# A change to a kernel

A Trainium2 kernel in Tile. Each change is traced through the code before it is run; then its result is given, and at the end why.

## The inputs

From the reference program:

~~~python
D_MODEL = 1024
BATCH = 1
SEQ = 1024
DEPTH = 1
D_FF = 2816
HEAD_DIM = 64
NSA_HEADS = 8
NSA_KV_GROUPS = 2
NSA_HPG = NSA_HEADS // NSA_KV_GROUPS
CMP_BLOCK = 32
CMP_STRIDE = 16
CMP_HIDDEN = 256
SEL_BLOCK = 64
SEL_TOP_N = 16
SEL_Q_BLOCK = 64
WINDOW = 512
WIN_Q_BLOCK = 128
FOX_HEADS = 8
FOX_Q_BLOCK = 128
MEM_LEN = 256
MEM_HEADS = 4
MEM_HEAD_DIM = D_MODEL // MEM_HEADS
NUM_BUCKETS = 32
MAX_DISTANCE = 128
RMS_EPS = 1e-6
NEG_INF = -1e30
FORCE_BONUS = 1e4
NSA_Q = NSA_HEADS * HEAD_DIM
NSA_KV = NSA_KV_GROUPS * HEAD_DIM
FOX_W = FOX_HEADS * HEAD_DIM
IN_SPLITS = (NSA_Q, NSA_KV, NSA_KV, NSA_KV, NSA_KV, NSA_KV, NSA_KV, 3 * NSA_HEADS,
             FOX_W, FOX_W, FOX_W, FOX_HEADS, D_MODEL, D_MODEL)
IN_WIDTH = NSA_Q + 6 * NSA_KV + 3 * NSA_HEADS + 3 * FOX_W + FOX_HEADS + 2 * D_MODEL
kernel_name = 'hybrid_nsa_fox_macaron'
~~~

The reference program's inputs, by name, type and shape:

~~~text
x: float32 [1, 1024, 1024]
mem: float32 [1, 256, 1024]
rel_bias_table: float32 [32, 8]
ffn1_norm: float32 [1, 1024]
ffn1_w_gate: float32 [1, 1024, 2816]
ffn1_w_up: float32 [1, 1024, 2816]
ffn1_w_down: float32 [1, 2816, 1024]
mix_norm: float32 [1, 1024]
mix_w_in: float32 [1, 1024, 4896]
mix_b_forget: float32 [1, 8]
cmp_pos_k: float32 [1, 32, 64]
cmp_pos_v: float32 [1, 32, 64]
cmp_k_w1: float32 [1, 2048, 256]
cmp_k_w2: float32 [1, 256, 64]
cmp_v_w1: float32 [1, 2048, 256]
cmp_v_w2: float32 [1, 256, 64]
w_up_nsa: float32 [1, 512, 1024]
w_up_fox: float32 [1, 512, 1024]
mix_w_out: float32 [1, 1024, 1024]
mem_q_norm: float32 [1, 1024]
mem_kv_norm: float32 [1, 1024]
mem_w_q: float32 [1, 1024, 1024]
mem_w_kv: float32 [1, 1024, 2048]
mem_w_o: float32 [1, 1024, 1024]
ffn2_norm: float32 [1, 1024]
ffn2_w_gate: float32 [1, 1024, 2816]
ffn2_w_up: float32 [1, 1024, 2816]
ffn2_w_down: float32 [1, 2816, 1024]
final_norm: float32 [1024]
~~~

## The kernel

This version passes the check below. Parts that the changes do not touch are left out, as marked.

~~~python
import math
from contextlib import ExitStack
import numpy as np
import concourse.bass as bass
import concourse.tile as tile
from concourse import mybir
from concourse.masks import make_identity
F32 = mybir.dt.float32
F32R = mybir.dt.float32r
BF16 = mybir.dt.bfloat16
AF = mybir.ActivationFunctionType
ALU = mybir.AluOpType
AX = mybir.AxisListType.X
PSUM = bass.MemoryType.PSUM
DRAM = bass.MemoryType.DRAM
P = 128
S = 1024
D = 1024
NT = S // P
KC = D // P
DFF = 2816
NFF = DFF // P
EPS = 1e-6
NEG = -1e30
_NORMS = ["ffn1_norm", "mix_norm", "mem_q_norm", "mem_kv_norm", "ffn2_norm", "final_norm"]
_OFF = dict(qn=0, kc=512, vc=640, ks=768, vs=896, kw=1024, vw=1152, g=1280, qf=1304, kf=1816,
            vf=2328, f=2840, ga=2848, gb=3872)
VW = 288
RVL = 384
def _pack(a):
    units, index = [], {}
    def add(key, u):
        u = u.reshape(P, -1)
        if u.shape[1] < 1024:
            u = np.concatenate([u, np.zeros((P, 1024 - u.shape[1]), np.float32)], 1)
        index[key] = len(units)
        units.append(u)
    def col(key, w, c0, n=P):
        add(key, w[:, c0:c0 + n].reshape(-1, P, n).transpose(1, 0, 2))
    def ffn(n):
        for c in range(NFF):
            col(("g" + n, c), a[f"ffn{n}_w_gate"][0], c * P)
            col(("u" + n, c), a[f"ffn{n}_w_up"][0], c * P)
            add(("d" + n, c), a[f"ffn{n}_w_down"][0][c * P:(c + 1) * P])
# ... lines 45 to 79 left out
def _bucket(n):
    nf = np.maximum(n, 1).astype(np.float32)
    large = 16 + (np.log(nf / np.float32(16)) / np.float32(math.log(8.0)) * np.float32(16)).astype(np.int32)
    return np.where(n < 16, n, np.minimum(large, 31))
def _constants():
    p, c = np.arange(P)[:, None], np.arange(P)[None, :]
    tri = np.where(c > p, -NEG, 0.0)
    win = np.where(c <= p, -NEG, 0.0)
    upper = np.where(p <= c, 1.0, 0.0)
    row = np.where(p >= 31, 1.0, 0.0)
    cst = np.concatenate([tri, win, upper, row], 1).astype(np.float32)
    dist = 255 - np.arange(RVL)
    hot = (np.arange(32)[:, None] == _bucket(dist)[None, :]) & (dist >= 0)[None, :]
    neg = np.broadcast_to(np.where(dist < 0, -NEG, 0.0), (8, RVL))
    return cst, hot.astype(np.float32), np.ascontiguousarray(neg, np.float32)
# ... lines 95 to 110 left out
class Filler:
    def __init__(self, blk, hT, mx, pp, gates):
        self.blk, self.hT, self.mx, self.pp = blk, hT, mx, pp
        self.gates, self.todo, self.cur = list(gates), [], None
        self.units = 0
        self.ready = {}
        self.stretch, self.extra = 1.1, 300.0
    def add(self, key, evac):
        self.todo.append((key, evac))
    def weight(self, key):
        if key not in self.ready:
            self.ready[key] = self.blk.weight(key)
        return self.ready[key]
    def upcoming(self):
        keys = [k for k, _ in self.todo] + self.gates
        return keys[0] if keys else None
    def chunk(self, key, evac):
        w = self.weight(key)
        del self.ready[key]
        for hf in range(2):
            ps = self.pp.tile([P, 512], F32, name="pj", tag="mm", bufs=1)
            for k in range(KC):
                if hf == 0 and k == 3 and self.upcoming():
                    self.weight(self.upcoming())
                for a, b in ((0, 0), (0, 1), (1, 0)):
                    self.blk.nc.tensor.matmul(ps, w[a][:, k * P:(k + 1) * P], self.hT[hf][b][:, k, :],
                                              start=k == 0 and a == b == 0, stop=k == KC - 1 and a == 1)
                    yield 216
            r = evac(hf, ps)
            yield None
            if r is not None:
                for _ in r:
                    yield None
    def gate_evac(self, key):
        name, c = key
        nc = self.blk.nc
        def evac(hf, ps):
            t = self.mx.tile([P, 512], F32, name="tg", tag="tg", bufs=1)
            nc.scalar.activation(t, ps, AF.Tanh, scale=0.5)
            nc.gpsimd.dma_start(self.blk.gd[name][c, :, hf * 512:hf * 512 + 512], t)
        return evac
    def begin(self, gates=True):
        if self.todo:
            key, evac = self.todo.pop(0)
        elif self.gates and gates:
            key = self.gates.pop(0)
            evac = self.gate_evac(key)
        else:
            return False
        self.cur = self.chunk(key, evac)
        return True
    def share(self, x, y, z):
        dve = act = pe = 0.0
        rows = lambda g: [n * P for n in g["nb"]]
        if x:
            for n in rows(x):
                dve += 1.04 * n + 70 + (200 if x["mask"] is not None else 0) + (135 if x["cmp"] else 0)
                pe += 2 * max(n, 256) / 2.4 + (110 if x["cmp"] else 0)
        if y:
            for n, on in zip(rows(y), y["on_act"]):
                act += 0.83 * n + 190 + (330 if y["cmp"] else 0)
                dve += 145 + (100 if y["cmp"] else 0)
                if on:
                    act += 0.83 * n + 150
                else:
                    dve += 0.52 * n + 65
        if z:
            for b0, n, k in z["banks"]:
                act += 0.83 * 256 * n + 55
                dve += 1.04 * 256 * n + 70
                pe += n * 428
            if z["last"]:
                dve += 400
                act += 264
        return max(0.0, max(dve, act) * self.stretch + self.extra - pe)
    def __call__(self, ns, gates=True):
        while ns > 0:
            if self.cur is None and not self.begin(gates):
                return
            try:
                v = next(self.cur)
            except StopIteration:
                self.cur = None
                continue
            if v is None:
                return
            ns -= v
    def finish(self, gates=False):
        while self.cur is not None or self.todo or (gates and self.gates):
            self(1e9, gates)
class Block:
    def __init__(self, ctx, tc, io, index, upto=99):
        self.ctx, self.tc, self.nc, self.io, self.index = ctx, tc, tc.nc, io, index
        self.upto = upto
        pool = lambda name, bufs, **k: ctx.enter_context(tc.tile_pool(name=name, bufs=bufs, **k))
        nc = self.nc
        self.const = pool("const", 1)
        self.ident = self.const.tile([P, P], F32, name="ident")
        make_identity(nc, self.ident)
        self.mhalf = self.const.tile([P, 1], F32, name="mhalf")
        nc.vector.memset(self.mhalf, -0.5)
        cst = self.const.tile([P, 3 * P + 1], F32, name="cst")
# ... lines 213 to 215 left out
        self.zeros = self.const.tile([P, P], F32, name="zeros")
        nc.vector.memset(self.zeros, 0.0)
        self.ones = self.const.tile([P, P], F32, name="ones")
        nc.vector.memset(self.ones, 1.0)
        self.wp = pool("wp", 3)
        self.hp = pool("hp", 2)
        self.dr = pool("dr", 1, space=DRAM)
    def weight(self, key, pool=None):
        nc = self.nc
        pool = pool or self.wp
        raw = self.wp.tile([P, 1024], F32, name="wraw", bufs=2)
        nc.sync.dma_start(raw, self.io["w"][self.index[key]])
        hi = pool.tile([P, 1024], F32R, name="whi")
        nc.scalar.copy(hi, raw)
        lo = pool.tile([P, 1024], F32R, name="wlo")
        nc.vector.tensor_sub(lo, raw, hi.bitcast(F32))
        return hi, lo
    def mm3(self, out, a, b, first, last):
        mm = self.nc.tensor.matmul
        mm(out, a[0], b[0], start=first, stop=False)
        mm(out, a[0], b[1], start=False, stop=False)
        mm(out, a[1], b[0], start=False, stop=last)
    def gain(self, name, pool):
        g = pool.tile([P, D], F32, name="gain", tag="gain", bufs=1)
        j = _NORMS.index(name)
        self.nc.gpsimd.dma_start(g, self.io["gains"][j:j + 1, :].to_broadcast([P, D]))
        return g
    def rms(self, x, g, out):
        nc = self.nc
        junk = self.sm.tile([P, D], BF16, name="junk", bufs=1)
        ss = self.sm.tile([P, 1], F32, name="ss")
        nc.scalar.activation(junk, x, AF.Square, scale=1.0 / math.sqrt(D), accum_out=ss)
        v = self.sm.tile([P, 1], F32, name="var")
        nc.gpsimd.tensor_scalar_add(v, ss, EPS)
        r = self.sm.tile([P, 1], F32, name="rstd")
        nc.gpsimd.tensor_tensor(r, v, self.mhalf, op=ALU.pow)
        nc.vector.scalar_tensor_tensor(out, x, r, g, op0=ALU.mult, op1=ALU.mult)
    def norm_T(self, x, g, hT, off, pp, tag):
        nc = self.nc
        xn = self.sm.tile([P, D], F32, name="xn", bufs=2)
        self.rms(x, g, xn)
        for j in range(KC // 4):
            ps = pp.tile([P, 4, P], F32, name="psT", tag=tag)
            for q in range(4):
                k = 4 * j + q
                self.tr(ps[:, q, :], xn[:, k * P:(k + 1) * P])
            hi = hT[0][:, 4 * j:4 * j + 4, off:off + P]
            nc.scalar.copy(hi, ps)
            nc.vector.tensor_sub(hT[1][:, 4 * j:4 * j + 4, off:off + P], ps, hi.bitcast(F32))
    def new_hT(self):
        return [[self.hp.tile([P, KC, 512], F32R, name=f"hT{s}") for s in ("hi", "lo")] for _ in range(2)]
    def tr(self, out, src):
        k = src.shape[0]
        self.nc.tensor.transpose(out, src, self.ident[0:k, 0:k])
    def proj_T(self, key, hT, pp, evac, tag="mm", bufs=None):
        w = self.weight(key)
        for hf in range(len(hT)):
            n = hT[hf][0].shape[2]
            ps = pp.tile([P, n], F32, name="pj", tag=tag, bufs=bufs)
            for k in range(KC):
                self.mm3(ps, [z[:, k * P:(k + 1) * P] for z in w], [z[:, k, :] for z in hT[hf]],
                         k == 0, k == KC - 1)
            evac(hf, ps)
    def split(self, src, hi, lo):
        self.nc.scalar.copy(hi, src)
        self.nc.vector.tensor_sub(lo, src, hi.bitcast(F32))
    def ffn(self, n, x, hT, done):
        nc, tc = self.nc, self.tc
        with tc.tile_pool(name="ffn" + n, bufs=3) as fp, \
                tc.tile_pool(name="ffnd" + n, bufs=2) as dp, \
                tc.tile_pool(name="ffnps" + n, bufs=4, space=PSUM) as pp:
            def up(c, ws, g, hf):
                pg = pp.tile([P, 512], F32, name="pg", tag="mm")
                pu = pp.tile([P, 512], F32, name="pu", tag="mm")
# ... lines 290 to 293 left out
                sil = fp.tile([P, 512], F32, name="sil")
                nc.scalar.activation(sil, pg, AF.Silu)
                gu = fp.tile([P, 512], F32, name="gu")
# ... lines 297 to 299 left out
            def down(t, gs, wd):
                for ch in range(2):
                    po = pp.tile([P, 512], F32, name="po", tag="acc")
                    for q in range(len(gs)):
                        self.mm3(po, [z[:, t * P:(t + 1) * P] for z in gs[q]],
                                 [z[:, ch * 512:ch * 512 + 512] for z in wd[q]],
                                 q == 0, q == len(gs) - 1)
                    xs = x[t][:, ch * 512:ch * 512 + 512]
                    nc.vector.scalar_tensor_tensor(xs, po, 0.5, xs, op0=ALU.mult, op1=ALU.add)
            for c0 in range(0, NFF, 2):
                group = (c0, c0 + 1)
                gs = [[fp.tile([P, S], F32R, name=f"g{s}", bufs=4) for s in ("hi", "lo")] for _ in group]
                if c0 + 2 < NFF:
# ... lines 313 to 317 left out
                    for t in range(NT):
                        down(t, gs, wd)
                else:
                    wd = None
                    for hf in range(2):
                        for c, g in zip(group, gs):
# ... lines 324 to 328 left out
    def memory_kv(self, load_x):
        nc, tc, io = self.nc, self.tc, self.io
        self.kd = self.dr.tile([8, P, 2, 256], F32, name="kd")
        self.vd = self.dr.tile([2, 2, P, 2, 512], F32, name="vd")
        with tc.tile_pool(name="mkv", bufs=2) as mp, tc.tile_pool(name="mkvps", bufs=4, space=PSUM) as pp:
            g = self.gain("mem_kv_norm", mp)
            mT = [mp.tile([P, KC, 256], F32R, name=f"mT{s}", bufs=1) for s in ("hi", "lo")]
            for t in range(2):
                m = mp.tile([P, D], F32, name="m")
                nc.sync.dma_start(m, io["mem"][t])
                self.norm_T(m, g, mT, t * P, pp, "T")
            for c in range(8):
                load_x(c)
                def evac(hf, ps):
                    kt = mp.tile([P, 2, 256], F32R, name="kt")
                    self.split(ps, kt[:, 0, :], kt[:, 1, :])
                    nc.gpsimd.dma_start(self.kd[c], kt.bitcast(F32))
                self.proj_T(("mk", c), [mT], pp, evac)
            for ch in range(2):
                pv = [pp.tile([P, 512], F32, name="pv", tag="mm") for _ in range(2)]
# ... lines 349 to 355 left out
                for t in range(2):
                    vt = mp.tile([P, 2, 512], F32R, name="vt")
                    self.split(pv[t], vt[:, 0, :], vt[:, 1, :])
                    nc.gpsimd.dma_start(self.vd[ch, t], vt.bitcast(F32))
    def compress(self, hT, mx):
        nc, tc, io = self.nc, self.tc, self.io
        kcc = [mx.tile([P, 64], F32, name=f"kcc_{g}") for g in range(2)]
        vcs = [mx.tile([64, P], F32R, name=f"vcs_{g}") for g in range(2)]
        with tc.tile_pool(name="cmp", bufs=1) as cp, tc.tile_pool(name="cmpps", bufs=1, space=PSUM) as pp:
            self.bias_rows(cp, pp)
            blocks = []
            for which in "kv":
                kc = cp.tile([P, 2, S], F32, name="kcraw", bufs=2)
                nc.vector.memset(kc[64:P, :, S - 1:S], 0.0)
                def evac(hf, ps):
                    for g in range(2):
                        src = ps[64 * g:64 * g + 64, :]
                        nc.scalar.copy(kc[0:64, g, hf * 512:hf * 512 + 512], src)
                        if hf == 0:
                            nc.scalar.copy(kc[64:P, g, 0:511], src[:, 1:512])
                        else:
                            nc.scalar.copy(kc[64:P, g, 511:1023], src)
                self.proj_T((which + "c", 0), hT, pp, evac, bufs=5)
                blocks.append(kc)
            for wi, which in enumerate("kv"):
                kc = blocks[wi]
                pos = cp.tile([P, 16], F32, name="pos", bufs=2)
                nc.gpsimd.dma_start(pos, io["pos"][wi])
                w2r = cp.tile([P, 2, 64], F32, name="w2r", bufs=2)
                nc.gpsimd.dma_start(w2r, io["w2"][wi])
                w2 = [cp.tile([P, 2, 64], F32R, name=f"w2{s}", bufs=2) for s in ("hi", "lo")]
                self.split(w2r, *w2)
                flat = cp.tile([P, 16, 2, 64], F32, name="flat")
# ... lines 389 to 395 left out
                fl = [cp.tile([P, 16, P], F32R, name=f"flat{s}") for s in ("hi", "lo")]
                self.split(flat.rearrange("p a g n -> p a (g n)"), *fl)
                ph = pp.tile([P, 256], F32, name="ph", tag="c", bufs=2)
# ... lines 399 to 404 left out
                v = cp.tile([P, 256], F32, name="gv")
                nc.scalar.copy(v, ph)
                u = cp.tile([P, 256], F32, name="gu")
# ... lines 408 to 412 left out
                pt = pp.tile([P, 2, P], F32, name="pt", tag="c", bufs=2)
                for q in range(2):
                    self.tr(pt[:, q, :], u[:, q * P:(q + 1) * P])
                ht = [cp.tile([P, 2, P], F32R, name=f"ht{s}") for s in ("hi", "lo")]
                nc.scalar.activation(ht[0], pt, AF.Copy, scale=0.5)
                nc.vector.scalar_tensor_tensor(ht[1], pt, 0.5, ht[0].bitcast(F32), op0=ALU.mult, op1=ALU.subtract)
                if which == "k":
                    po = pp.tile([64, P], F32, name="pk", tag="c", bufs=2)
# ... lines 421 to 426 left out
                else:
                    for g in range(2):
                        po = pp.tile([64, 64], F32, name="pvc", tag="c", bufs=2)
# ... lines 430 to 434 left out
        return kcc, vcs
    def gates(self, name, hT, tp, pp, chunks, tag="mm", bufs=None):
        nc = self.nc
        for c in chunks:
            def evac(hf, ps):
                t = tp.tile([P, 512], F32, name="tg", tag="tg", bufs=1)
                nc.scalar.activation(t, ps, AF.Tanh, scale=0.5)
                nc.gpsimd.dma_start(self.gd[name][c, :, hf * 512:hf * 512 + 512], t)
            self.proj_T((name, c), hT, pp, evac, tag, bufs)
    def bias_rows(self, mx, pp):
        nc, io = self.nc, self.io
        hot = mx.tile([32, RVL], F32, name="hot")
        nc.gpsimd.dma_start(hot, io["hot"])
        neg = mx.tile([8, RVL], F32, name="neg")
        nc.gpsimd.dma_start(neg, io["neg"])
        tb = mx.tile([32, 8], F32, name="tb")
        nc.gpsimd.dma_start(tb, io["tbl"])
        last = mx.tile([32, 8], F32, name="last")
        nc.gpsimd.dma_start(last, io["tbl"][31:32, :].to_broadcast([32, 8]))
        nc.vector.tensor_sub(tb, last, tb)
        ps = pp.tile([8, RVL], F32, name="pr", tag="c", bufs=2)
        nc.tensor.matmul(ps, tb, hot, start=True, stop=True)
        nc.vector.tensor_add(neg, ps, neg)
        row = self.dr.tile([1, 8 * RVL], F32, name="rvrow")
        nc.gpsimd.dma_start(row.rearrange("o (h u) -> (o h) u", u=RVL), neg)
        self.rv = self.dr.tile([P, 8 * RVL], F32, name="rv")
        nc.gpsimd.dma_start(self.rv, row.to_broadcast([P, 8 * RVL]))
    def bias_tile(self, c, mx):
        nc = self.nc
        bs = [mx.tile([P, S], F32, name="bias", tag="b", bufs=2) for _ in range(2)]
        e = mx.tile([P, 2, P], F32, name="be", bufs=1)
        nc.gpsimd.memset(e[:, :, 0:47], 0.0)
        nc.gpsimd.memset(e[:, :, 63:128], -NEG)
        for h, b in enumerate(bs):
            nc.gpsimd.memset(b[:, 0:768], 0.0)
            at = (2 * c + h) * RVL + 127
            src = self.rv[0:1, at:at + 1]
            nc.gpsimd.dma_start(b[:, 768:], bass.AP(tensor=src.tensor, offset=src.offset,
                                                    ap=[[8 * RVL - 1, P], [1, 256]]))
            nc.gpsimd.tensor_copy(e[:, h, 47:63], b[:, 783:1024:16])
        return bs, e
    def evac_q(self, Q, hi_at):
        nc = self.nc
        def evac(hf, ps):
            sl = slice(hf * 512, hf * 512 + 512)
            for e in range(2):
                h0 = hi_at[e]
                src, hi = ps[64 * e:64 * e + 64, :], Q[e][h0:h0 + 64, sl]
                nc.scalar.activation(hi, src, AF.Copy, scale=-0.125)
                nc.vector.scalar_tensor_tensor(Q[e][64 - h0:128 - h0, sl], src, -0.125, hi.bitcast(F32),
                                               op0=ALU.mult, op1=ALU.subtract)
        return evac
    def evac_k(self, K1, K2):
        nc = self.nc
        def evac(hf, ps):
            sl = slice(hf * 512, hf * 512 + 512)
            for e in range(2):
                src = ps[64 * e:64 * e + 64, :]
                nc.scalar.copy(K1[e][0:64, sl], src)
                nc.scalar.copy(K1[e][64:P, sl], src)
                nc.vector.tensor_sub(K2[64 * e:64 * e + 64, sl], src, K1[e][64 * e:64 * e + 64, sl].bitcast(F32))
        return evac
    def evac_v(self, V, mx, pp):
        nc = self.nc
        def evac(hf, ps):
            vt = mx.tile([P, 512], F32, name="vt", tag="tg", bufs=1)
            nc.scalar.copy(vt, ps)
            yield
            pt = pp.tile([P, 4, 2, 64], F32, name="pvt", tag="T", bufs=2)
            for q in range(4):
                self.tr(pt[:, q].rearrange("p h d -> p (h d)"), vt[:, q * P:(q + 1) * P])
            for e in range(2):
                v = V[e][:, 4 * hf:4 * hf + 4, :]
                self.split(pt[:, :, e, :], v[:, :, 0:64], v[:, :, 64:P])
        return evac
    def g_scores(self, g, e, ps_s):
        mm = self.nc.tensor.matmul
        i, r, k0, nb = g["i"][e], g["r"], g["k0"], g["nb"][e]
        ps = ps_s.tile([P, S], F32, name="s")
        if nb <= 4:
            off, pieces = 0, [(0, 0, max(2, nb))]
        else:
            a = min(4, nb - 2)
            off = (4 - a) * P
            pieces = [(off, 0, a), (512, a, nb - a)]
        Q = g["Q"][e]
        q = Q[:, i * P:(i + 1) * P]
        q1 = Q[r:r + 64, i * P:(i + 1) * P]
        for at, b, n in pieces:
            ks = slice((k0 + b) * P, (k0 + b + n) * P)
            out = ps[:, at:at + n * P]
            mm(out, q, g["K1"][:, ks], start=True, stop=False)
            mm(out, q1, g["K2"][r:r + 64, ks], start=False, stop=True)
        if g["cmp"]:
            mm(ps[:, 896:960], q.bitcast(F32), g["cmp"][0], start=True, stop=True)
        g["s"][e] = (ps, off)
    def ttr_min(self, out, a, b, acc):
        self.nc.vector.tensor_tensor_reduce(out=out, in0=a, in1=b, op0=ALU.add, op1=ALU.min,
                                            scale=1.0, scalar=3.0e38, accum_out=acc)
    def g_bias(self, g, e, mx):
        nc = self.nc
        ps, off = g["s"][e]
        n = g["nb"][e] * P
        s = ps[:, off:off + n]
        if g["mask"] is not None:
            at = n - P if g["kind"] == "fox" else 0
            nc.vector.tensor_add(s[:, at:at + P], s[:, at:at + P], g["mask"])
        m = mx.tile([P, 2], F32, name="m", bufs=8)
        p = mx.tile([P, S], F32, name="p", bufs=6)
        b = g["bias"][e]
        b = b[:, 0:n] if g["kind"] == "fox" else b[:, S - n:]
        self.ttr_min(p[:, 0:n], s, b, m[:, 1:2])
        if g["cmp"]:
            z = p[:, 896:960]
            w0 = 56 - 8 * g["i"][e]
            self.ttr_min(z, ps[:, 896:960], g["cmp"][1][:, e, w0:w0 + 64], m[:, 0:1])
            g["z"][e] = z
        g["s"][e] = None
        g["p"][e], g["m"][e] = p, m
    def g_exp(self, g, e, mx):
        nc = self.nc
        n = g["nb"][e] * P
        p, m = g["p"][e], g["m"][e]
        l = mx.tile([P, 2], F32, name="l", bufs=8)
        nc.scalar.activation(p[:, 0:n], p[:, 0:n], AF.Exp, bias=m[:, 1:2], scale=-1.0, accum_out=l[:, 1:2])
        if g["cmp"]:
            z = g["z"][e]
            nc.scalar.activation(z, z, AF.Exp, bias=m[:, 0:1], scale=-1.0, accum_out=l[:, 0:1])
        g["l"][e] = l
    def g_rcp(self, g, e, mx):
        nc = self.nc
        l = g["l"][e]
        lo = 0 if g["cmp"] else 1
        r = mx.tile([P, 2], F32, name="r", bufs=8)
        nc.vector.reciprocal(r[:, lo:], l[:, lo:])
        if g["gate"]:
            nc.vector.tensor_mul(r[:, lo:], r[:, lo:], g["gate"][e])
        g["rs"][e] = r
    def g_scale(self, g, e):
        nc = self.nc
        n = g["nb"][e] * P
        p, r = g["p"][e], g["rs"][e]
        if g["on_act"][e]:
            nc.scalar.activation(p[:, 0:n], p[:, 0:n], AF.Copy, scale=r[:, 1:2])
        else:
            nc.vector.tensor_scalar_mul(p[:, 0:n], p[:, 0:n], r[:, 1:2])
        if g["cmp"]:
            nc.vector.tensor_scalar_mul(g["z"][e], g["z"][e], r[:, 0:1])
    def g_banks(self, g):
        nb = max(g["nb"])
        banks = [(b, min(2, nb - b), P) for b in range(0, nb, 2)]
        return banks + ([(0, 1, 64)] if g["cmp"] else [])
    def g_T(self, g, j, pp):
        b0, n, k = g["banks"][j]
        pt = pp.tile([P, 2, 2, P], F32, name="pt", tag="T", bufs=2)
        for b in range(n):
            for e in range(2):
                if k == 64:
                    src = g["z"][e]
                elif b0 + b < g["nb"][e]:
                    src = g["p"][e][:, (b0 + b) * P:(b0 + b + 1) * P]
                else:
                    src = self.zeros
                self.tr(pt[0:k, b, e, :], src)
        g["pt"][j] = pt
    def g_hi(self, g, j, mx):
        b0, n, k = g["banks"][j]
        hi = mx.tile([P, 2, 2 * P], F32R, name="pthi", bufs=2)
        src = g["pt"][j][0:k, 0:n].rearrange("p b e q -> p b (e q)")
        self.nc.scalar.copy(hi[0:k, 0:n, :], src)
        g["hi"][j] = hi
    def g_lo(self, g, j, mx):
        b0, n, k = g["banks"][j]
        lo = mx.tile([P, 2, 2 * P], F32R, name="ptlo", bufs=2)
        src = g["pt"][j][0:k, 0:n].rearrange("p b e q -> p b (e q)")
        self.nc.vector.tensor_sub(lo[0:k, 0:n, :], src, g["hi"][j][0:k, 0:n, :].bitcast(F32))
        g["lo"][j] = lo
    def g_pv(self, g, j, pp):
        b0, n, k = g["banks"][j]
        u = g["unit"]
        if "pv" not in u:
            u["pv"] = pp.tile([P, 2 * P], F32, name="pv", bufs=1)
            u["fresh"] = True
        for b in range(n):
            v = g["cmp"][2] if k == 64 else g["V"][:, g["k0"] + b0 + b, :]
            last = g["last"] and j == len(g["banks"]) - 1 and b == n - 1
            for z in ("hi", "lo"):
                self.nc.tensor.matmul(u["pv"], v, g[z][j][0:k, b, :], start=u["fresh"], stop=last and z == "lo")
                u["fresh"] = False
    def g_out(self, g, mx):
        nc = self.nc
        pv = g["unit"]["pv"]
        t = mx.tile([64, 2 * P], F32, name="tmp", bufs=1)
        nc.scalar.copy(t, pv[64:P, :])
        if g["kind"] == "fox":
            h, m = g["at"]
            o = mx.tile([64, 2 * P], F32, name="o", tag="o", bufs=1)
            nc.vector.tensor_add(o, pv[0:64, :], t)
            nc.gpsimd.dma_start(self.od[4 + h // 2, 64 * (h % 2):64 * (h % 2) + 64, m * 256:m * 256 + 256], o)
        else:
            c, i = g["at"]
            o = mx.tile([P, P], F32, name="o", tag="o", bufs=1)
            for e in range(2):
                nc.vector.tensor_add(o[64 * e:64 * e + 64, :], pv[0:64, e * P:(e + 1) * P], t[:, e * P:(e + 1) * P])
            nc.gpsimd.dma_start(self.od[c, :, i * P:(i + 1) * P], o)
    def group(self, **k):
        g = dict(mask=None, cmp=None, gate=None, k0=0, last=True, unit={}, on_act=(True, True))
        g.update(k)
        for n in ("s", "p", "z", "m", "l", "rs"):
            g[n] = [None, None]
        g["banks"] = self.g_banks(g)
        for n in ("pt", "hi", "lo"):
            g[n] = [None] * len(g["banks"])
        return g
    def nsa_groups(self, c, i, Q, K, V, kcs, be):
        gr, nb, unit = c // 2, i + 1, {}
        kcc, vcs = kcs
        common = dict(i=(i, i), r=64 * gr, Q=Q, bias=be[0], unit=unit, at=(c, i), kind="nsa")
        h = 2 * c
        k0 = max(0, i - 4)
        return [
            self.group(K1=K[0][0][gr], K2=K[0][1], V=V[0][gr], nb=(nb, nb), last=False, on_act=(False, False),
                       gate=[self.gate[:, i, 8 + h + e:9 + h + e] for e in range(2)], **common),
            self.group(K1=K[1][0][gr], K2=K[1][1], V=V[1][gr], nb=(nb - k0, nb - k0), k0=k0,
                       mask=self.win if i >= 4 else None, cmp=(kcc[gr], be[1], vcs[gr]), on_act=(True, False),
                       gate=[self.gate[:, i, h + e:h + e + 17:16] for e in range(2)], **common),
        ]
    def steps(self, pipe, groups, mx, pp, ps_s, fill):
        for new in groups:
            x, y, z = new, pipe[0], pipe[1]
            nb = len(z["banks"]) if z else 0
            budget = fill.share(x, y, z)
            parts = 2 * max(nb, 2) + 1
            some = lambda: fill(budget / parts)
            def bank(j):
                self.g_T(z, j, pp)
                self.g_hi(z, j, mx)
                some()
                self.g_lo(z, j, mx)
            if x:
                self.g_scores(x, 0, ps_s)
            if y:
                self.g_exp(y, 0, mx)
            if z:
                bank(0)
            else:
                some()
            if x:
                self.g_bias(x, 0, mx)
            if y:
                self.g_exp(y, 1, mx)
                self.g_rcp(y, 0, mx)
            if x:
                self.g_scores(x, 1, ps_s)
            if nb > 1:
                bank(1)
            some()
            if y:
                self.g_scale(y, 0)
                self.g_rcp(y, 1, mx)
            if nb:
                self.g_pv(z, 0, pp)
            if x:
                self.g_bias(x, 1, mx)
            for j in range(2, nb):
                bank(j)
                self.g_pv(z, j - 1, pp)
                some()
            if y:
                self.g_scale(y, 1)
            some()
            if nb > 1:
                self.g_pv(z, nb - 1, pp)
            if z and z["last"]:
                self.g_out(z, mx)
            pipe[0], pipe[1] = x, y
    def small_columns(self, hT, V, mx, sp, pp):
        nc = self.nc
        gf = sp(32, NT)
        ws = [self.weight(("sv", j)) for j in range(3)]
        for t in range(NT):
            ps = pp.tile([P, VW], F32, name="psv", tag="mm")
            off = (t % 4) * P
            for k in range(KC):
                w = [z[:, (k % 3) * VW:(k % 3 + 1) * VW] for z in ws[k // 3]]
                self.mm3(ps, [z[:, k, off:off + P] for z in hT[t // 4]], w, k == 0, k == KC - 1)
            for kind in range(2):
                for g in range(2):
                    v = V[kind][g]
                    j = kind * P + g * 64
                    self.split(ps[:, j:j + 64], v[:, t, 0:64], v[:, t, 64:P])
            nc.scalar.copy(gf[:, t, :], ps[:, 2 * P:VW])
        nc.scalar.activation(self.gate, gf[:, :, 0:24], AF.Tanh, scale=0.5)
        nc.vector.tensor_scalar(self.gate, self.gate, 0.5, 0.5, op0=ALU.mult, op1=ALU.add)
        nc.vector.tensor_scalar_mul(self.gate[:, 0, 0:8], self.gate[:, 0, 0:8], self.rowmask)
        return gf
    def forget(self, gf, sp, pp):
        nc = self.nc
        bf = sp(8)
        nc.gpsimd.dma_start(bf, self.io["bf"].to_broadcast([P, 8]))
        z, e, u, w = (sp(8, NT) for _ in range(4))
        nc.vector.tensor_tensor(z, gf[:, :, 24:32], bf.unsqueeze(1).to_broadcast([P, NT, 8]), op=ALU.add)
        nc.vector.scalar_tensor_tensor(e, z, -1.0, z, op0=ALU.mult, op1=ALU.max)
        nc.scalar.activation(e, e, AF.Exp, scale=-1.0)
        nc.vector.tensor_scalar_add(u, e, 1.0)
        nc.vector.tensor_scalar_add(w, u, -1.0)
        nc.vector.tensor_sub(w, e, w)
        nc.scalar.activation(e, u, AF.Ln)
        nc.vector.reciprocal(u, u)
        nc.vector.tensor_mul(w, w, u)
        nc.vector.tensor_add(e, e, w)
        ls = sp(NT, 8)
        nc.vector.scalar_tensor_tensor(ls.rearrange("p h b -> p b h"), z, 0.0, e, op0=ALU.min, op1=ALU.subtract)
        lp = sp(NT, 8)
        nc.vector.memset(lp[:, :, 0:1], 0.0)
        for b in range(1, NT):
            nc.vector.tensor_add(lp[:, :, b:b + 1], lp[:, :, b - 1:b], ls[:, :, b - 1:b])
        ps = pp.tile([P, 64], F32, name="pcs", tag="mm")
        flat = lambda t: t.rearrange("p h b -> p (h b)")
        nc.tensor.matmul(ps, self.upper, flat(ls), start=True, stop=False)
        nc.tensor.matmul(ps, self.ones, flat(lp), start=False, stop=True)
        cs = sp(64)
        nc.vector.tensor_copy(cs, ps)
        pt = pp.tile([64, P], F32, name="pct", tag="mm")
        self.tr(pt, cs)
        ct = sp(P)[0:64, :]
        nc.vector.tensor_copy(ct, pt)
        self.cd = self.dr.tile([8, S], F32, name="cd")
        nc.gpsimd.dma_start(self.cd.rearrange("h (b p) -> (h b) p", p=P), ct)
    def attention(self, hT):
        nc, tc = self.nc, self.tc
        with tc.tile_pool(name="mixc", bufs=1) as mc:
            self.gate = mc.tile([P, NT, 24], F32, name="gate")
            kcs = self.compress(hT, mc)
            with tc.tile_pool(name="mix", bufs=1) as mx:
                big = lambda n, tag, bufs: mx.tile([P, S], F32R, name=n, tag=tag, bufs=bufs)
                K = []
                V = [[mx.tile([P, NT, P], F32R, name="v", tag="V", bufs=4) for _ in range(2)] for _ in range(2)]
                with tc.tile_pool(name="mixp", bufs=7, space=PSUM) as pp:
                    for n in ("ks", "kw"):
                        K1, K2 = [big("k1", "K1", 4) for _ in range(2)], big("k2", "K2", 3)
                        self.proj_T((n, 0), hT, pp, self.evac_k(K1, K2))
                        K.append((K1, K2))
                    area = mx.tile([P, S], F32, name="area", tag="b", bufs=2)
                    used = [0]
                    def sp(n, m=None):
                        k = n * (m or 1)
                        v = area[:, used[0]:used[0] + k]
                        used[0] += k
                        return v if m is None else v.rearrange("p (m n) -> p m n", n=n)
                    gf = self.small_columns(hT, V, mx, sp, pp)
                    self.forget(gf, sp, pp)
                    Q = [big("q", "Q", 4) for _ in range(2)]
                    self.proj_T(("qn", 0), hT, pp, self.evac_q(Q, (0, 0)))
                with tc.tile_pool(name="ats", bufs=2, space=PSUM) as ps_s, \
                        tc.tile_pool(name="atm", bufs=1, space=PSUM) as pp, tc.manual_schedule():
                    gates = [("ga", j) for j in range(3, 8)] + [("gb", j) for j in range(8)]
                    fill = Filler(self, hT, mx, pp, gates)
                    pipe = [None, None]
                    fox = lambda: ([big("q", "Q", 4) for _ in range(2)], [big("k1", "K1", 4) for _ in range(2)],
                                   big("k2", "K2", 3),
                                   [mx.tile([P, NT, P], F32R, name="v", tag="V", bufs=4) for _ in range(2)])
                    def request(t):
                        for n, ev in (("qf", self.evac_q(t[0], (0, 64))), ("kf", self.evac_k(t[1], t[2])),
                                      ("vf", self.evac_v(t[3], mx, pp))):
                            fill.add((n, fill.units), ev)
                        fill.units += 1
                    for c in range(4):
                        be = self.bias_tile(c, mx)
                        if c < 3:
                            Qn = [big("q", "Q", 4) for _ in range(2)]
                            fill.add(("qn", c + 1), self.evac_q(Qn, (64 * ((c + 1) // 2),) * 2))
                        else:
                            cur = fox()
                            request(cur)
                        groups = [g for i in range(NT) for g in self.nsa_groups(c, i, Q, K, V, kcs, be)]
                        self.steps(pipe, groups, mx, pp, ps_s, fill)
                        fill.finish()
                        if c < 3:
                            Q = Qn
                    for u in range(4):
                        groups = []
                        for e in range(2):
                            h = 2 * u + e
                            cb = mx.tile([P, S], F32, name="cb", tag="b", bufs=2)
                            nc.gpsimd.dma_start(cb, self.cd[h:h + 1, :].to_broadcast([P, S]))
                            groups += [self.group(kind="fox", at=(h, m), i=(2 * m, 2 * m + 1), nb=(2 * m + 1, 2 * m + 2),
                                                  r=64 * e, Q=[cur[0][e]] * 2, K1=cur[1][e], K2=cur[2], V=cur[3][e],
                                                  bias=[cb, cb], mask=self.tri) for m in range(4)]
                        self.steps(pipe, groups[:2], mx, pp, ps_s, fill)
                        if u < 3:
                            nxt = fox()
                            request(nxt)
                        self.steps(pipe, groups[2:], mx, pp, ps_s, fill)
                        if u < 3:
                            fill.finish()
                            cur = nxt
                    self.steps(pipe, [None, None], mx, pp, ps_s, fill)
                    fill.finish(True)
    def combine(self):
        nc, tc = self.nc, self.tc
        y = self.new_hT()
        with tc.tile_pool(name="comb", bufs=2) as cp, tc.tile_pool(name="combp", bufs=4, space=PSUM) as pp:
            o = []
            for c in range(8):
                raw = cp.tile([P, S], F32, name="oraw")
                nc.sync.dma_start(raw, self.od[c])
                o.append([cp.tile([P, S], F32R, name=f"o{s}", bufs=8) for s in ("hi", "lo")])
                self.split(raw, *o[c])
            for j in range(4):
                wa, wb = self.weight(("ua", j)), self.weight(("ub", j))
                for q in range(2):
                    c = 2 * j + q
                    tg = []
                    for n in ("ga", "gb"):
                        t = cp.tile([P, S], F32, name="t" + n)
                        nc.sync.dma_start(t, self.gd[n][c])
                        tg.append(t)
                    for hf in range(2):
                        sl = slice(hf * 512, hf * 512 + 512)
                        v = []
                        for w, oc, t in ((wa, o[:4], tg[0]), (wb, o[4:], tg[1])):
                            ps = pp.tile([P, 512], F32, name="pu", tag="mm")
                            for k in range(4):
                                at = (q * 4 + k) * P
                                self.mm3(ps, [z[:, at:at + P] for z in w], [z[:, sl] for z in oc[k]], k == 0, k == 3)
                            r = cp.tile([P, 512], F32, name="yv", bufs=4)
# ... lines 862 to 869 left out
    def out_proj(self, name, y, x, wp, pp, done):
        nc = self.nc
        for ch in range(2):
            ws = [self.weight((name, ch, j), wp) for j in range(4)]
            for t in range(NT):
                po = pp.tile([P, 512], F32, name="po", tag="acc")
# ... lines 876 to 883 left out
    def cross(self, hT):
        nc, tc = self.nc, self.tc
        with tc.tile_pool(name="mem", bufs=2) as mp, tc.tile_pool(name="memp", bufs=2, space=PSUM) as pp:
            qs = []
            for c in range(8):
                q = [mp.tile([P, S], F32R, name=f"q{s}", bufs=8) for s in ("hi", "lo")]
                def evac(hf, ps):
                    sl = slice(hf * 512, hf * 512 + 512)
                    self.split(ps, q[0][:, sl], q[1][:, sl])
# ... lines 893 to 895 left out
            for h in range(4):
                kt = mp.tile([P, 2, 2, 256], F32R, name="kt")
                for j in range(2):
                    nc.sync.dma_start(kt[:, j].bitcast(F32), self.kd[2 * h + j])
                vt = mp.tile([P, 2, 2, 256], F32R, name="vt")
# ... lines 901 to 903 left out
                for hf in range(2):
                    pts = [pp.tile([P, 4, P], F32, name="pT", tag="T", bufs=4) for _ in range(2)]
                    for q in range(4):
                        t = 4 * hf + q
                        ps = pp.tile([P, 256], F32, name="sc", tag="sc")
# ... lines 909 to 911 left out
                        mn = mp.tile([P, 1], F32, name="mn", bufs=4)
                        nc.vector.tensor_reduce(mn, ps, axis=AX, op=ALU.max)
                        nc.vector.tensor_scalar_mul(mn, mn, -0.0625)
                        p = mp.tile([P, 256], F32, name="p", bufs=4)
                        l = mp.tile([P, 1], F32, name="l", bufs=4)
                        nc.scalar.activation(p, ps, AF.Exp, bias=mn, scale=0.0625, accum_out=l)
                        r = mp.tile([P, 1], F32, name="r", bufs=4)
                        nc.vector.reciprocal(r, l)
                        nc.vector.tensor_scalar_mul(p, p, r)
                        for b in range(2):
                            self.tr(pts[b][:, q, :], p[:, b * P:(b + 1) * P])
                    pt = []
                    for b in range(2):
                        z = [mp.tile([P, 512], F32R, name=f"pt{s}", bufs=4) for s in ("hi", "lo")]
                        src = pts[b].rearrange("p q n -> p (q n)")
                        self.split(src, *z)
                        pt.append(z)
                    for j in range(2):
                        po = pp.tile([P, 512], F32, name="po", tag="mm")
                        for b in range(2):
                            self.mm3(po, [vt[:, b, s, j * P:(j + 1) * P] for s in range(2)], pt[b], b == 0, b == 1)
                        self.split(po, o[hf][0][:, 2 * h + j, :], o[hf][1][:, 2 * h + j, :])
        return o
    def run(self):
        nc, tc, io = self.nc, self.tc, self.io
        dr = self.dr
        xd = dr.tile([NT, P, D], F32, name="xd")
        self.gd = {n: dr.tile([8, P, S], F32, name=n) for n in ("ga", "gb")}
        self.od = dr.tile([8, P, S], F32, name="od")
        scratch = lambda: tc.tile_pool(name="sm", bufs=4)
        hT = None
        with tc.tile_pool(name="x1", bufs=1) as xp, scratch() as self.sm:
            x = [xp.tile([P, D], F32, name=f"x{t}") for t in range(NT)]
            self.memory_kv(lambda t: nc.sync.dma_start(x[t], io["x"][t]))
            g = self.gain("ffn1_norm", self.sm)
            hT = self.new_hT()
            with tc.tile_pool(name="ps0", bufs=4, space=PSUM) as pp:
# ... lines 949 to 952 left out
            def done(t, pp, tag):
                nc.gpsimd.dma_start(xd[t], x[t])
                if not hT2:
                    hT2.extend(self.new_hT())
                self.norm_T(x[t], g2, hT2[t // 4], (t % 4) * P, pp, tag)
# ... lines 958 to 961 left out
        with tc.tile_pool(name="x2", bufs=1) as xp, scratch() as self.sm, \
                tc.tile_pool(name="wow", bufs=5) as wp, tc.tile_pool(name="wops", bufs=4, space=PSUM) as pp:
            g = self.gain("mem_q_norm", self.sm)
            x = [xp.tile([P, D], F32, name=f"x{t}") for t in range(NT)]
            for t in range(NT):
                nc.scalar.dma_start(x[t], xd[t])
            def done(t, pp, tag):
                nc.gpsimd.dma_start(xd[t], x[t])
                if t % 4 == 0:
                    hT3.append([self.hp.tile([P, KC, 512], F32R, name=f"hT{s}") for s in ("hi", "lo")])
                self.norm_T(x[t], g, hT3[t // 4], (t % 4) * P, pp, tag)
# ... lines 973 to 975 left out
        with tc.tile_pool(name="x3", bufs=1) as xp, scratch() as self.sm:
            g = self.gain("ffn2_norm", self.sm)
            x = [xp.tile([P, D], F32, name=f"x{t}") for t in range(NT)]
            for t in range(NT):
                nc.scalar.dma_start(x[t], xd[t])
            def done(t, pp, tag):
                if t % 4 == 0:
                    hT4.append([self.hp.tile([P, KC, 512], F32R, name=f"hT{s}") for s in ("hi", "lo")])
                self.norm_T(x[t], g, hT4[t // 4], (t % 4) * P, pp, tag)
            with tc.tile_pool(name="mow", bufs=5) as wp, tc.tile_pool(name="mops", bufs=4, space=PSUM) as pp:
                self.out_proj("mo", o, x, wp, pp, done)
            gf = self.gain("final_norm", self.sm)
            def final(t, pp, tag):
                out = self.sm.tile([P, D], F32, name="xn", bufs=2)
                self.rms(x[t], gf, out)
                nc.sync.dma_start(io["out"][t], out)
            self.ffn("2", x, hT4, final)
def build(nc, arrays, index, upto=99):
    import concourse.tile as _tile
    io = {}
    for name, a in arrays.items():
        io[name] = nc.dram_tensor(f"in_{name}_dram", a.shape, mybir.dt.from_np(a.dtype), kind="ExternalInput").ap()
    io["out"] = nc.dram_tensor("out_0_dram", (NT, P, D), F32, kind="ExternalOutput").ap()
    with _tile.TileContext(nc) as tc, ExitStack() as ctx:
        Block(ctx, tc, io, index, upto).run()
    return {f"in_{n}_dram": a for n, a in arrays.items()}
def kernel(**inputs):
    import concourse.bacc as _bacc
    from concourse.bass_utils import run_bass_kernel_spmd as _run
    arrays, index = _arrays(inputs)
    nc = _bacc.Bacc("TRN2", target_bir_lowering=False, num_devices=1)
    feeds = build(nc, arrays, index)
    r = _run(nc, [feeds], core_ids=[0])
    return r.results[0]["out_0_dram"].reshape(1, S, D)
~~~

## The check

Each version is built for the chip and then run in the instruction-level simulator with its race detector on. The run must end, and the outputs must be finite and agree with the reference within bounds. A version can fail by a data race, a semaphore race, a deadlock, NaN or inf, wrong values, a read of memory that it has not written, or a refusal by the build. The simulator fills memory that was never written with NaN and refuses most reads of bytes that still belong to an earlier tile. Tile gives a tile its slot at its first write; tiles of one tag take their slots in the order in which the code first writes them, while other ready work may be reordered; a deadlock over slots is found when the kernel is built.

## Change 1, to the kernel above

~~~diff
--- before.py
+++ after.py
@@ -662,52 +662,65 @@
     def steps(self, pipe, groups, mx, pp, ps_s, fill):
         for new in groups:
             x, y, z = new, pipe[0], pipe[1]
+            late = pipe[2]
             nb = len(z["banks"]) if z else 0
             budget = fill.share(x, y, z)
-            parts = 2 * max(nb, 2) + 1
-            some = lambda: fill(budget / parts)
-            def bank(j):
-                self.g_T(z, j, pp)
-                self.g_hi(z, j, mx)
-                some()
-                self.g_lo(z, j, mx)
             if x:
                 self.g_scores(x, 0, ps_s)
-            if y:
-                self.g_exp(y, 0, mx)
             if z:
-                bank(0)
-            else:
-                some()
+                self.g_T(z, 0, pp)
+                self.g_hi(z, 0, mx)
             if x:
                 self.g_bias(x, 0, mx)
             if y:
+                self.g_exp(y, 0, mx)
+            if late:
+                late()
+            if nb > 1:
+                self.g_T(z, 1, pp)
+            fill(0.4 * budget)
+            if z:
+                self.g_lo(z, 0, mx)
+            if nb > 1:
+                self.g_hi(z, 1, mx)
+            if y:
                 self.g_exp(y, 1, mx)
                 self.g_rcp(y, 0, mx)
+            if nb > 1:
+                self.g_lo(z, 1, mx)
             if x:
                 self.g_scores(x, 1, ps_s)
             if nb > 1:
-                bank(1)
-            some()
+                self.g_pv(z, 0, pp)
+            if y:
+                self.g_rcp(y, 1, mx)
+            if x:
+                self.g_bias(x, 1, mx)
             if y:
                 self.g_scale(y, 0)
-                self.g_rcp(y, 1, mx)
-            if nb:
-                self.g_pv(z, 0, pp)
-            if x:
-                self.g_bias(x, 1, mx)
+            rest = 0.6 * budget / max(1, nb - 1)
+            if nb <= 2:
+                fill(rest)
             for j in range(2, nb):
-                bank(j)
+                self.g_T(z, j, pp)
+                self.g_hi(z, j, mx)
+                fill(rest)
+                self.g_lo(z, j, mx)
                 self.g_pv(z, j - 1, pp)
-                some()
-            if y:
+                if j == 2 and y:
+                    self.g_scale(y, 1)
+            if nb <= 2 and y:
                 self.g_scale(y, 1)
-            some()
-            if nb > 1:
+            if nb > 2:
+                fill(rest)
+            def late(z=z, nb=nb):
                 self.g_pv(z, nb - 1, pp)
-            if z and z["last"]:
-                self.g_out(z, mx)
-            pipe[0], pipe[1] = x, y
+                if z["last"]:
+                    self.g_out(z, mx)
+            pipe[:] = [x, y, late if z else None]
+        if groups and groups[-1] is None and pipe[2]:
+            pipe[2]()
+            pipe[2] = None
     def small_columns(self, hT, V, mx, sp, pp):
         nc = self.nc
         gf = sp(32, NT)
@@ -790,7 +803,7 @@
                         tc.tile_pool(name="atm", bufs=1, space=PSUM) as pp, tc.manual_schedule():
                     gates = [("ga", j) for j in range(3, 8)] + [("gb", j) for j in range(8)]
                     fill = Filler(self, hT, mx, pp, gates)
-                    pipe = [None, None]
+                    pipe = [None, None, None]
                     fox = lambda: ([big("q", "Q", 4) for _ in range(2)], [big("k1", "K1", 4) for _ in range(2)],
                                    big("k2", "K2", 3),
                                    [mx.tile([P, NT, P], F32R, name="v", tag="V", bufs=4) for _ in range(2)])
~~~

### Trace

1. The hunks, in diff order.
 - `late = pipe[2]`: a closure slot in `pipe`.
 - `parts`, `some` and `bank` go; the filler is now called as `fill(0.4 * budget)` and `fill(rest)`.
 - Bank 0's `g_T`/`g_hi` stay early and `g_lo(z, 0)` stays behind the first fill. `g_T(z, 1)` (PSUM tag "T", bufs 2) moves in front of that fill, `g_hi(z, 1)`/`g_lo(z, 1)` behind it.
 - `g_exp`, `g_rcp`, `g_scale` shift (tiles p, m, l, r).
 - The last `g_pv` and `g_out` move into `late` (tags pthi, ptlo, pv, tmp, o).
 - A flush runs when `groups[-1] is None`; `pipe` becomes three long.

2. The closure. `def late(z=z, nb=nb)` binds by default argument, and the call `late()` uses the value read from `pipe[2]` at the top. With z None, None is stored. The final call has groups `[None, None]`: trip 1 runs the previous closure and takes the next-to-last group as z; trip 2 runs that one's closure and takes the last group; then the flush runs its closure. Every group gets its last product exactly once.

3. PSUM tag "pv", bufs 1. Does a new unit take the bank before the old unit's `g_out` is issued? `late()` (last product, then `g_out`) comes before `g_pv(z, 0)`, and for nb = 1 the new unit's first product waits for the next step's `late`. For NSA, group A's deferred product precedes B's in the same unit, so `u["fresh"]` gives one `start=True`, at the first matmul into the bank. `stop` still falls on B's last. No early claim.

4. Tags "pthi" and "ptlo", bufs 2. Entering a step, the previous z's last hi/lo are still owed to `late`. `g_hi(z, 0)` takes the other slot, whose `g_pv` was issued a step earlier. `g_hi(z, 1)` follows `late()`. For j = 2, `g_pv(z, 0)` has already been issued; for j = 3, `g_pv(z, 1)`. The slots rotate soundly for nb = 1, 2 and 4.

5. Tiles p, m, l, r. `g_exp(y, 0)` precedes `g_rcp(y, 0)`, `g_exp(y, 1)` precedes `g_rcp(y, 1)`, and both scales are issued in the same step, before y becomes z. p has 6 buffers for x, y and z; `late` reads only hi, lo, V and pv. Nothing is read unscaled or too early.

6. PSUM space: ats 2 x 2 banks, plus mm 1, T 2, pv 1, makes 8; unchanged.

7. Tag "T" with two slots is shared with the filler: `pt = pp.tile([P, 4, 2, 64], F32, name="pvt", tag="T", bufs=2)` in `evac_v`. Which "T" tiles are live at each fill? Before the change, `bank(j)` made `g_T`, `g_hi`, `some()`, `g_lo`: one live, one free. Now `fill(0.4 * budget)` comes after `g_T(z, 0)` and `g_T(z, 1)`, while `g_lo(z, 0)`, `g_hi(z, 1)` and `g_lo(z, 1)` are still to be issued. For nb > 1 both slots are held there. The fills in the j loop hold one, and the trailing fill none.

8. What if `pvt` is first written in that fill? Its transposes on TensorE need a slot, so need `g_lo(z, 0)` on VectorE. The same piece of `evac_v` issues `self.split(...)`, whose `tensor_sub` on VectorE reads pvt, ahead of `g_lo(z, 0)` in the code. The region is under `tc.manual_schedule()`, so the written order is taken as the queue order, and the Trainium skill says VectorE's queue is strict FIFO. Then tensor_sub waits for the transpose, the transpose for a slot, the slot for `g_lo`, and `g_lo` sits behind tensor_sub: a cycle. Releasing through pt1 is no way out, for it needs `g_lo(z, 1)`, later still.

9. Does any "vf" evacuation reach that fill? `chunk` yields None after `evac`, again after the vt copy, and a None ends the fill call. So pvt comes in the second fill call after the one that finishes the 24 matmuls of a half (216 each). Run c = 3, where `request(cur)` queues qf, kf, vf and `finish()` left `cur` None. Budgets from `share`, rounded:
 - s0 (x A0, y B7, z A7): ACT 4700, PE 3851, budget 1619; about 9 matmuls.
 - s1: 942, 5; s2: 1399, 7 (total 21). s3: 1767; the first fill ends qf half 0, the second gives 5.
 - s4: 1341, 7; s5: 1857, 10 (22). s6: 1351; first fill ends qf, second gives 4 of kf.
 - s7: 2025, 10; s8: 1368, 7 (21). s9: 2554; ends kf half 0, then 8.
 - s10: 1463, 9 (17). s11: 2644; 5, then kf ends in the second fill, then 3 + 3 of vf half 0.
 - s12: 1407, 3 + 2 + 2 (13).
 - s13 (z = B5, 4 banks): 2790; fills of 1116 and three of 558: 19, 22, then 24 reached with time left and `evac` created; the last fill issues the vt copy and stops.
 - s14 (z = A6, nb = 7, 4 banks): budget about 1427, positive, so `fill(0.4 * budget)` resumes the generator directly at pvt.

10. How sensitive is that? Entering s13 with about 10 to 15 matmuls gives the same fill, so small rounding does not move it. If rounding did, vf is evacuated eight times in all (two halves, four requests), and a fox step of 2, 3 or 4 banks offers one bad fill among 2, 3 or 4. Evacuations inside `fill.finish()` are safe, since each step has issued every `g_lo` by its end.

11. Remaining places. Filler tag "mm" has one buffer: its next half's first matmul follows the evacuation of the former, as issued by `chunk`. V slots: the deferred product of an old unit is issued at the next step's `late`, whereas a new unit's vf comes only after qf and kf. A final group with nb = 1 works with `rest = 0.6 * budget / 1`. No wrong operand or unwritten read appears; all operands are old ones.

12. Weighing: steps 2 to 6 and 11 close. Steps 7 to 9 show a two-slot tag asked for a third live tile, with the release queued behind a reader of that third tile. It would be met at build, when slots are assigned, before any value could be compared. What remains uncertain is the rounding of the fill counts and how the manual schedule orders VectorE. Forecast: a deadlock over the "T" slots.

Verdict before the run: it deadlocks (chance of passing: 8 in 100).

### Result

The version deadlocked.

~~~text
DeadlockException: Deadlock detected!
Tile wraw_12016 (needed by I-12017, InstDMACopy from kernel.py::227) is waiting for a slot of tag 'wraw' (without tag= or offset=, a tile's tag is its name) of pool 'wp' (bufs=2); all of that tag's slots are held by wraw_11587, wraw_11921.
Tile pvt_11307 (needed by I-11308, InstMatmult from kernel.py::269) is waiting for a slot of tag 'T' of pool 'atm' (bufs=2); all of that tag's slots are held by pt_11281, pt_11302.
Tile cb_11486 (needed by I-11487, InstDMACopy from kernel.py::833) is waiting for a slot of tag 'b' of pool 'mix' (bufs=2); all of that tag's slots are held by bias_10188, bias_10189.
If the tiles on a line above must be live at the same time, raise bufs= for their tag or give some of them another tag.
  line 1020, in kernel: feeds = build(nc, arrays, index)
  line 1012, in build: with _tile.TileContext(nc) as tc, ExitStack() as ctx:
~~~

## Trying a fix

Steps 7 to 9 found it: pvt_11307 waits for tag 'T' while pt_11281 and pt_11302 hold both slots. The line set too early is `g_T(z, 1)`, ahead of `fill(0.4 * budget)`. A repair must leave one 'T' slot free at that fill; moving this transpose behind it suffices.

~~~diff
--- before.py
+++ after.py
@@ -677,7 +677,7 @@
             if late:
                 late()
+            fill(0.4 * budget)
             if nb > 1:
                 self.g_T(z, 1, pp)
-            fill(0.4 * budget)
             if z:
                 self.g_lo(z, 0, mx)
~~~

At every fill at most one pt is now unreleased, so pvt gets the other slot. Its transposes and both splits are issued in one piece of the generator, so `g_T(z, 1)` waits only for reads already queued. The PSUM total stays at 8 banks. The deferred `late` product still precedes reuse of pv, pthi, ptlo and V. The risk left is a fault in the flush or deferred products that the deadlock hid; it looks small. Chance of passing: 90 in 100.

The patched version passed the check.

The run confirms that the patched version builds and passes the simulator; it was not run on a chip. The patch cures the fault, giving up the part of the change that queued z's second transposes before the first fill's matmuls.

"A repair must leave one 'T' slot free at that fill" is too strong: a pvt kept out of tag "T", in a slot whose last read is already queued, needs none.

## Why change 1 failed

A tile that a fill writes needs a slot whose last reader is already queued, or is queued without waiting on that tile. That follows from Tile's slots being given at first write, and likely from `tc.manual_schedule()` keeping the written order per engine.

Before the change, `bank(j)` ran `g_T`, `g_hi`, `some()`, `g_lo`, so at most one "T" tile was held at any fill and one slot stayed free.

On a chip. The build stops while the instructions are being ordered, so no program exists and nothing reaches a chip.

The trace in hindsight. The forecast was right, by the cause the message names. Steps 7 and 8 decided it.

Step 9's hand-counted budgets, down to "resumes the generator directly at pvt" in s14, are estimates; the message does not name the step, so that place is likely, not shown. Step 8 took the manual schedule's order as queue order; the failing run and the pass of the patched version fit that, without printing the queue.

Step 9's rule that pvt comes in the second fill call after the one that finishes the 24 matmuls holds only if that call has time left. If its time ends with the 24th matmul, the next call creates `evac`, and pvt comes one call later.

Step 10 is too wide in its margin. By the same fills of s13 (6, 3, 3 and 3 matmuls), an entry of 13 to 15 matmuls puts pvt in the first fill of s14. With 10 to 12, `evac` is created in the last fill of s13, the first fill of s14 issues the vt copy, and pvt falls in the second, where one "T" slot is free. Step 5's list of what `late` reads also omits `g["cmp"][2]`, which the compressed bank's product reads; its conclusion stands.

To carry over. When a reordering lets tiles hold all the slots of a tag across a call that can issue other work, list every tile of that tag the call may write, and check whether the reads that release the slots wait, on their own engine's queue or through another engine, for an instruction that needs the new tile.
